# A change to a kernel

A Trainium2 kernel in Tile for eight cores. Each change is traced through the code before it is run; then its result is given, and at the end why.

## The inputs

From the reference program:

~~~python
D_MODEL = 1024
BATCH = 1
SEQ = 256
DEPTH = 1
D_FF = 2816
A_HEADS = 8
A_HEAD_DIM = 64
A_WIDTH = A_HEADS * A_HEAD_DIM
MOBA_BLOCK = 256
MOBA_TOPK = 3
Q_CHUNK = 64
G_GROUPS = 8
G_CHUNK = 128
G_WIDTH = 512
G_GROUP_DIM = G_WIDTH // G_GROUPS
IN_WIDTH = 3 * A_WIDTH + 2 * G_WIDTH
N_BRANCHES = 2
EPS = 1e-6
kernel_name = "hybrid_moba_gmlp_macaron_block"
_drawn_inputs = setup_float32
def setup_float32(seed: int = 0) -> dict:
    key = jax.random.key(0)
    ks = jax.random.split(key, 24)
    L, D = DEPTH, D_MODEL
    def w(k, shape, fan_in, mult=1.0):
        return jax.random.normal(k, shape, jnp.float32) * (mult * fan_in ** -0.5)
    def gain(k, shape):
        return 1.0 + 0.05 * jax.random.normal(k, shape, jnp.float32)
    def bias(k, shape, s=0.02):
        return s * jax.random.normal(k, shape, jnp.float32)
    return {
        "x": jax.random.normal(ks[0], (BATCH, SEQ, D), jnp.float32),
        "ffn1_norm": gain(ks[1], (L, D)),
        "ffn1_w_gate": w(ks[2], (L, D, D_FF), D),
        "ffn1_w_up": w(ks[3], (L, D, D_FF), D),
        "ffn1_w_down": w(ks[4], (L, D_FF, D), D_FF),
        "mix_norm": gain(ks[5], (L, D)),
        "w_in": w(ks[6], (L, D, IN_WIDTH), D),
        "gmlp_ln_g": gain(ks[7], (L, G_WIDTH)),
        "gmlp_ln_b": bias(ks[8], (L, G_WIDTH)),
        "gmlp_w_s": w(ks[9], (L, G_GROUPS, G_CHUNK, G_CHUNK), G_CHUNK, 0.5),
        "gmlp_b_s": 1.0 + bias(ks[10], (L, G_GROUPS, G_CHUNK), 0.05),
        "w_branch_attn": w(ks[11], (L, A_WIDTH, D), A_WIDTH),
        "w_branch_gmlp": w(ks[12], (L, G_WIDTH, D), G_WIDTH),
        "w_gate": w(ks[13], (L, D, N_BRANCHES * D), D),
        "b_gate": bias(ks[14], (L, N_BRANCHES * D)),
        "w_out": w(ks[15], (L, D, D), D),
        "ffn2_norm": gain(ks[16], (L, D)),
        "ffn2_w_gate": w(ks[17], (L, D, D_FF), D),
        "ffn2_w_up": w(ks[18], (L, D, D_FF), D),
        "ffn2_w_down": w(ks[19], (L, D_FF, D), D_FF),
        "final_norm": gain(ks[20], (D,)),
    }
def setup_float32(seed=0):
    import zlib
    import numpy as np
    out = dict(_drawn_inputs(seed))
    spreads = {}
    factors = {'gmlp_ln_g': 8.0,
     'gmlp_ln_b': 34.678,
     'gmlp_b_s': 3.592,
     'b_gate': 8.0,
     'ffn2_norm': 3.061}
    for name, (base, spread) in spreads.items():
        noise = np.random.default_rng([zlib.crc32(name.encode()), seed]).standard_normal(out[name].shape)
        drawn = base * np.exp(spread * noise) if base else spread * noise
        out[name] = __import__('jax').numpy.asarray(drawn.astype(out[name].dtype))
    for name, factor in factors.items():
        out[name] = (out[name] * factor).astype(out[name].dtype)
    return out
def setup_inputs():
    return {k: jnp.asarray(v).astype(jnp.bfloat16) for k, v in setup_float32(0).items()}
~~~

## The kernel

This version passes the check below. Lines that stand in the diff are not repeated here, as marked.

~~~python
import ml_dtypes
import numpy as np
import concourse.bass as bass
from concourse import mybir
BF = mybir.dt.bfloat16
F32 = mybir.dt.float32
I32 = mybir.dt.int32
AF = mybir.ActivationFunctionType
OP = mybir.AluOpType
AX = mybir.AxisListType
ET = mybir.EngineType
C8 = ("core_a", "core_b", "hbm")
EPS = 1e-6
P = 128
CH = (128, 128, 96)
def input_shard_spec():
    return {
        "ffn1_w_gate": (None, None, C8),
        "ffn1_w_up": (None, None, C8),
        "ffn1_w_down": (None, C8, None),
        "gmlp_ln_g": (None, C8),
        "gmlp_ln_b": (None, C8),
        "gmlp_w_s": (None, C8, None, None),
        "gmlp_b_s": (None, C8, None),
        "w_branch_attn": (None, None, C8),
        "w_branch_gmlp": (None, None, C8),
        "w_out": (None, None, C8),
        "ffn2_norm": (None, C8),
        "ffn2_w_gate": (None, None, C8),
        "ffn2_w_up": (None, None, C8),
        "ffn2_w_down": (None, None, C8),
        "final_norm": (C8,),
    }
def _consts():
    c = np.zeros((P, 400), np.float32)
    c[:, 0:128] = np.eye(P)
    for p in range(P):
        c[p, 128 + p % 16] = 0.5
    i = np.arange(P)
    c[:, 144:272] = np.where(i[None, :] <= i[:, None], 0.0, -1e30)
    c[:, 272:400] = np.where(i[None, :] >= i[:, None], 1.0, 0.0)
    return c.astype(ml_dtypes.bfloat16)
def kernel(tc, ins, outs):
    nc = tc.nc
    G = [list(range(8))]
    cst_np = _consts()
    cst1_d = nc.inline_tensor(np.ascontiguousarray(cst_np[:, 0:144]), name="cst_one")
    cst2_d = nc.inline_tensor(np.ascontiguousarray(cst_np[:, 144:400]), name="cst_two")
    with (
        tc.sbuf_pool(name="w", bufs=1) as wp,
        tc.sbuf_pool(name="s", bufs=1) as sp,
        tc.psum_pool(name="ps", bufs=8) as pp,
        tc.manual_schedule(engines={ET.PE, ET.Activation, ET.DVE, ET.SP, ET.Pool}),
    ):
        def bank(name, shape=(P, 512), dt=F32):
            return pp.tile(list(shape), dt, name=name, tag="b")
        def sb(name, shape, dt=BF):
            return sp.tile(shape, dt, name=name)
        def mm(out, lhsT, rhs, start, stop):
            nc.tensor.matmul(out, lhsT, rhs, start=start, stop=stop, skip_group_check=True)
        V, A, PL = nc.vector, nc.scalar, nc.gpsimd
        def after(ins_, on):
# ... lines 63 to 80 stand in the diff
            l = sb(name + "_l", shape, F32)
            y = sb(name + "_y", shape, F32)
            A.activation(l[:], src, AF.Ln, bias=epsc[:], scale=scale)
            A.activation(y[:], l[:], AF.Exp, scale=-0.5)
            return y
        ld = nc.sync.dma_start
        LNEXP, SILU, GELU = "natural_log_exp_and_others", "silu_and_others", "gelu_apprx_tanh_and_others"
        x_in = ins["x"][0].rearrange("(a p) d -> p a d", p=P)
        x = sb("x", [P, 2, 1024])
        c1 = sb("c1", [P, 144])
        ld(out=x[:, 0, :], in_=x_in[:, 0, :])
        A.dma_start(out=c1[:], in_=cst1_d[:, :])
        ld(out=x[:, 1, :], in_=x_in[:, 1, :])
        grow = sb("grow", [8, 128])
        A.dma_start(out=grow[:], in_=ins["ffn1_norm"][0].rearrange("(k p) -> k p", p=P))
        A.preload_act_table_set(LNEXP)
        ident, sel = c1[:, 0:128], c1[:, 128:144]
        pid = nc.partition_id()
        rows = sb("rows", [16, 128])
        V.memset(rows[:], 0.0)
# ... lines 101 to 107 stand in the diff
            for t, n in ((wg1, "ffn1_w_gate"), (wu1, "ffn1_w_up")):
                ld(out=t[:, k:k + 2, :], in_=ins[n][0, 128 * k:128 * k + 256, :].rearrange("(k p) f -> p k f", p=P))
        wd1 = wp.tile([P, 3, 1024], BF, name="wd1")
        for c in range(3):
# ... lines 112 to 157 stand in the diff
            junk = sb("junk", [P, 1024])
            junk2 = sb("junk2", [P, 1024])
# ... lines 160 to 166 stand in the diff
            g1 = sb("g1", [P, 8], F32)
# ... lines 168 to 176 stand in the diff
            A.preload_act_table_set(SILU)
            gu = [[bank(f"gu{a}{c}", (P, 2, 128)) for c in range(3)] for a in range(2)]
            def hid_mm(a, c, k, wg, wu, rhs, first, last):
# ... lines 180 to 186 stand in the diff
            dg = sb("dg", [P, 2, 128], F32)
            rxb = sb("rxb", [P, 2, 128], F32)
# ... lines 189 to 244 stand in the diff
            sq1 = sb("sq1", [P, 2, 8, 16])
            o = [bank(f"o{a}", (P, 8, 16)) for a in range(2)]
# ... lines 247 to 255 stand in the diff
                for k in range(8):
# ... lines 257 to 274 stand in the diff
            wo = wp.tile([P, 8, 128], BF, name="wo")
# ... lines 276 to 473 stand in the diff
                y_mm(1, c)
            y_out(1)
            yt = sb("yt", [P, 2], F32)
            yl = sb("yl", [P, 2], F32)
# ... lines 478 to 490 stand in the diff
~~~

## The check

Each version is built for the chip and then run in the instruction-level simulator with its race detector on. The run must end, and the outputs must be finite and agree with the reference within bounds. A version can fail by a data race, a semaphore race, a deadlock, NaN or inf, wrong values, a read of memory that it has not written, or a refusal by the build. The simulator fills memory that was never written with NaN and refuses most reads of bytes that still belong to an earlier tile. Tile gives a tile its slot at its first write; tiles of one tag take their slots in the order in which the code first writes them, while other ready work may be reordered; a deadlock over slots is found when the kernel is built.

## Change 1, to the kernel above

~~~diff
--- before.py
+++ after.py
@@ -63,18 +63,6 @@
             tc.add_manual_dep(ins_.ins, on.ins.name,
                               mybir.DependencyInfo(mybir.DependencyClass.Sync, mybir.DependencyReason.DATA),
                               reason="load order")
-        def newton(name, src, scale, eps, n):
-            v = sb(name + "_v", [P, n], F32)
-            y = sb(name + "_y", [P, n], F32)
-            t = sb(name + "_t", [P, n], F32)
-            V.tensor_scalar(v[:], src, scale, eps, OP.mult, OP.add)
-            V.tensor_scalar(y[:].bitcast(I32), v[:].bitcast(I32), -0.5, float(0x5F1FFFF9), OP.mult, OP.add)
-            c = 0.703952253
-            for b, e in ((c * 2.38924456, -c), (1.5, -0.5)):
-                V.tensor_tensor(t[:], y[:], y[:], OP.mult)
-                V.scalar_tensor_tensor(t[:], t[:], e, v[:], OP.mult, OP.mult)
-                V.scalar_tensor_tensor(y[:], t[:], b, y[:], OP.add, OP.mult)
-            return y
         epsc = sb("epsc", [P, 1], F32)
         V.memset(epsc[:], EPS)
         def lnexp(name, src, scale, shape, bias=None):
@@ -101,7 +89,9 @@
         PL.dma_start(out=rows[0:8], in_=ins["mix_norm"][0].rearrange("(k p) -> k p", p=P))
         PL.dma_start(out=rows[8:9], in_=ins["ffn2_norm"][0:1, :])
         PL.dma_start(out=rows[9:11], in_=ins["b_gate"][0].rearrange("(j f) -> j f", j=2)[:, bass.ds(pid * 128, 128)])
-        PL.dma_start(out=rows[11:12], in_=ins["gmlp_b_s"][0])
+        PL.dma_start(out=rows[11:12, 0:64], in_=ins["gmlp_ln_g"][0:1, :])
+        bsr = sb("bsr", [1, 128])
+        PL.dma_start(out=bsr[:], in_=ins["gmlp_b_s"][0])
         wg1 = wp.tile([P, 8, 352], BF, name="wg1")
         wu1 = wp.tile([P, 8, 352], BF, name="wu1")
         for k in range(0, 8, 2):
@@ -112,46 +102,55 @@
             ld(out=wd1[0:CH[c], c, :], in_=ins["ffn1_w_down"][0, 128 * c:128 * c + CH[c], :])
         xo = sb("xo", [16, 2, 1024])
         ld(out=xo[:], in_=ins["x"][0].rearrange("(a p) d -> p a d", p=P)[bass.ds(pid * 16, 16)])
+        ws = sb("ws", [P, P])
+        ld(out=ws[:], in_=ins["gmlp_w_s"][0, 0])
         c2 = sb("c2", [P, 256])
         ld(out=c2[:], in_=cst2_d[:, :])
         caus, triu = c2[:, 0:128], c2[:, 128:256]
-        ws = sb("ws", [P, P])
-        ld(out=ws[:], in_=ins["gmlp_w_s"][0, 0])
+        lnb = sb("lnb", [P, 64])
+        ld(out=lnb[:], in_=ins["gmlp_ln_b"][0:1, :].broadcast_to([P, 64]))
         win = wp.tile([P, 8, 5, 64], BF, name="win")
-        for j, src in ((3, 0), (4, 1), (2, 4), (0, 2), (1, 3)):
+        for j, src in ((2, 4), (0, 2), (1, 3), (3, 0), (4, 1)):
             ld(out=win[:, :, j, :],
                in_=ins["w_in"][0].rearrange("(k p) (j f) -> p k j f", p=P, j=5)[:, :, src, bass.ds(pid * 64, 64)])
-        r1 = [sb(f"r1{a}", [P, 1024]) for a in range(2)]
-        nT = sb("nT", [P, 2, 8, 16, 8])
+        r1 = [[sb(f"r1{a}{h}", [P, 512]) for h in range(2)] for a in range(2)]
+        nT = [sb(f"nT{a}", [P, 8, 16, 8]) for a in range(2)]
         h1o = sb("h1o", [P, 2, 8, 16], F32)
-        stA = sb("stA", [P, 8, 12], F32)
-        cA = sb("cA", [P, 2, 8, 128])
-        mA = sb("mA", [P, 2, 8, 128])
-        hA = sb("hA", [P, 2, 8, 128])
-        sqA = sb("sqA", [P, 2, 8], F32)
-        HA = sb("HA", [P, 2, 3, 8, 128])
-        yA = sb("yA", [P, 2, 8, 128])
-        ysA = sb("ysA", [P, 2, 8], F32)
-        shared = [*r1, nT, h1o, stA, cA, mA, hA, sqA, HA, yA, ysA]
+        stA = [sb(f"stA{a}", [P, 8, 6], F32) for a in range(2)]
+        cAa = sb("cAa", [64, 8, 256])
+        cAg = [sb(f"cAg{a}", [P, 8, 128]) for a in range(2)]
+        mA = [sb(f"mA{a}", [P, 8, 128]) for a in range(2)]
+        hA = [sb(f"hA{a}", [P, 8, 128]) for a in range(2)]
+        sqA = [sb(f"sqA{a}", [P, 8], F32) for a in range(2)]
+        HA = [[sb(f"HA{a}{c}", [P, 8, 128]) for c in range(3)] for a in range(2)]
+        yA = [sb(f"yA{a}", [P, 8, 128]) for a in range(2)]
+        ysA = [sb(f"ysA{a}", [P, 8], F32) for a in range(2)]
+        shared = [*r1[0], *r1[1], *nT, h1o, *stA, cAa, *cAg, *mA, *hA, *sqA, *HA[0], *HA[1], *yA, *ysA]
+        wz = sb("wz", [P, 512])
+        V.memset(wz[:], 0.0)
         ones_b = sb("ones_b", [P, P])
         V.memset(ones_b[:], 1.0 / 1024)
         ones_f = sb("ones_f", [P, P], F32)
         V.memset(ones_f[:], 1.0)
         one_c = sb("one_c", [P, 1])
         V.memset(one_c[:], 1.0)
-        wz = sb("wz", [P, 512])
-        V.memset(wz[:], 0.0)
+        one_r = sb("one_r", [1, 64])
+        V.memset(one_r[:], 1.0)
+        epl = sb("epl", [P, 1], F32)
+        V.memset(epl[:], EPS * 128)
+        lnh = sb("lnh", [P, 1], F32)
+        V.memset(lnh[:], float(np.log(0.5)))
         def warm(n, name):
             b = bank(name)
             for _ in range(n):
                 mm(b[:], wz[:, 0:128], wz[:], True, True)
-        with tc.collective(replica_groups=G, shared_outs=[t[:] for t in shared], sems=25) as cc:
+        with tc.collective(replica_groups=G, shared_outs=[t[:] for t in shared], sems=29) as cc:
             sems = iter(cc.sems)
             def bcast(out, in_, acq, **kw):
                 s = next(sems)
                 inc = cc.remote_dma_broadcast_einops(out, in_, remote_sem=s, **kw)
                 cc.wait_inc(s, inc, acquire=[acq])
-            warm(6, "wm0")
+            warm(4, "wm0")
             hT1 = sb("hT1", [P, 2, 3, 128])
             xT = sb("xT", [P, 8, 256])
             ss = sb("ss", [P, 2], F32)
@@ -160,7 +159,7 @@
             tp = [bank(f"tp{i}", (P, 4, 256), BF) for i in range(2)]
             for a in range(2):
                 for k in range(8):
-                    nc.tensor.transpose(tp[k // 4][:, k % 4, 128 * a:128 * a + 128], x[:, a, 128 * k:128 * k + 128], ident)
+                    nc.tensor.transpose(tp[k % 2][:, k // 2, 128 * a:128 * a + 128], x[:, a, 128 * k:128 * k + 128], ident)
                 if a == 0:
                     gps = bank("gps", (P, 8), BF)
                     nc.tensor.transpose(gps[:], grow[:], ident[0:8, 0:8])
@@ -168,9 +167,9 @@
             V.tensor_copy(g1[:], gps[:])
             for k in range(8):
                 if k % 2:
-                    V.tensor_scalar(xT[:, k, :], tp[k // 4][:, k % 4, :], g1[:, k:k + 1], None, OP.mult)
+                    V.tensor_scalar(xT[:, k, :], tp[k % 2][:, k // 2, :], g1[:, k:k + 1], None, OP.mult)
                 else:
-                    A.activation(xT[:, k, :], tp[k // 4][:, k % 4, :], AF.Copy, scale=g1[:, k:k + 1])
+                    A.activation(xT[:, k, :], tp[k % 2][:, k // 2, :], AF.Copy, scale=g1[:, k:k + 1])
             A.activation(junk[:], x[:, 0, :], AF.Square, accum_out=ss[:, 0:1])
             V.scalar_tensor_tensor(junk2[:], x[:, 1, :], 1.0, x[:, 1, :], OP.mult, OP.mult, accum_out=ss[:, 1:2])
             rx = lnexp("rx", ss[:], 1.0 / 1024, [P, 2])
@@ -180,7 +179,7 @@
                 m = CH[c]
                 for j, w in enumerate((wg, wu)):
                     mm(gu[a][c][0:m, j, :], w[:, k, 128 * c:128 * c + m], rhs, first and j == 0, last)
-            for k in range(4):
+            for k in range(6):
                 for a in range(2):
                     for c in range(3):
                         hid_mm(a, c, k, wg1, wu1, xT[:, k, 128 * a:128 * a + 128], k == 0, False)
@@ -189,56 +188,62 @@
             rb = bank("rb", (P, 2, 128))
             for a in range(2):
                 V.tensor_scalar(dg[:, a], ident, rx[:, a:a + 1], None, OP.mult)
-            for a in range(2):
-                mm(rb[:, a], ones_f[:], dg[:, a], True, True)
             V.tensor_copy(rxb[:], rb[:])
             gsx = sb("gsx", [P, 2, 3, 128], F32)
             sgx = sb("sgx", [P, 2, 3, 128])
             p1 = sb("p1", [P, 2, 1024])
-            def down(a):
-                for h in range(2):
-                    d = bank(f"d{a}{h}")
-                    for c in range(3):
-                        m = CH[c]
-                        mm(d[:], hT1[0:m, a, c, :], wd1[0:m, c, 512 * h:512 * h + 512], c == 0, c == 2)
-                    if h == 0:
-                        A.activation(p1[:, a, 0:512], d[:], AF.Copy, scale=rx[:, a:a + 1])
-                    else:
-                        V.tensor_scalar(p1[:, a, 512:1024], d[:], rx[:, a:a + 1], None, OP.mult)
-                bcast(r1[a][:], p1[:, a, :], r1[a][:], rearrange="R (S p) f -> S (R p) f")
+            for a in range(2):
+                for c in range(3):
+                    for k in range(6, 8):
+                        hid_mm(a, c, k, wg1, wu1, xT[:, k, 128 * a:128 * a + 128], False, k == 7)
+                    if (a, c) == (0, 0):
+                        for b in range(2):
+                            mm(rb[:, b], ones_f[:], dg[:, b], True, True)
             for a in range(2):
                 for c in range(3):
                     m = CH[c]
-                    for k in range(4, 8):
-                        hid_mm(a, c, k, wg1, wu1, xT[:, k, 128 * a:128 * a + 128], False, k == 7)
                     V.tensor_tensor(gsx[0:m, a, c], gu[a][c][0:m, 0, :], rxb[0:m, a], OP.mult)
                     A.activation(sgx[0:m, a, c], gsx[0:m, a, c], AF.Silu)
-                    V.tensor_tensor(hT1[0:m, a, c], gu[a][c][0:m, 1, :], sgx[0:m, a, c], OP.mult)
-            for a in range(2):
-                down(a)
+                    if c:
+                        V.tensor_tensor(hT1[0:CH[c - 1], a, c - 1], gu[a][c - 1][0:CH[c - 1], 1, :], sgx[0:CH[c - 1], a, c - 1], OP.mult)
+                V.tensor_tensor(hT1[0:CH[2], a, 2], gu[a][2][0:CH[2], 1, :], sgx[0:CH[2], a, 2], OP.mult)
+            ev = None
+            for a in range(2):
+                for h in range(2):
+                    d = [bank(f"d{a}{h}{i}", (P, 256)) for i in range(2)]
+                    for i in range(2):
+                        for c in range(3):
+                            m = CH[c]
+                            o_ = 512 * h + 256 * i
+                            mm(d[i][:], hT1[0:m, a, c, :], wd1[0:m, c, o_:o_ + 256], c == 0, c == 2)
+                    A.activation(p1[:, a, 512 * h:512 * h + 256], d[0][:], AF.Copy, scale=rx[:, a:a + 1])
+                    e = V.tensor_scalar(p1[:, a, 512 * h + 256:512 * h + 512], d[1][:], rx[:, a:a + 1], None, OP.mult)
+                    if (a, h) == (1, 0):
+                        ev = e
+                    bcast(r1[a][h][:], p1[:, a, 512 * h:512 * h + 512], r1[a][h][:], rearrange="R (S p) f -> S (R p) f")
             A.preload_act_table_set(LNEXP)
+            wgt = wp.tile([P, 8, 2, 128], BF, name="wgt")
+            def ld_gate(j, k):
+                return ld(out=wgt[:, k:k + 4, j, :],
+                          in_=ins["w_gate"][0, 128 * k:128 * k + 512].rearrange("(k p) (j f) -> p k j f", p=P, j=2)[:, :, j, bass.ds(pid * 128, 128)])
+            after(ld_gate(0, 0), ev)
+            ld_gate(0, 4)
             rps = bank("rps", (P, 16), BF)
             nc.tensor.transpose(rps[:], rows[:], ident[0:16, 0:16])
             cols = sb("cols", [P, 16], F32)
             V.tensor_copy(cols[:], rps[:])
             hb = sb("hb", [P, 2], F32)
             V.tensor_scalar(hb[:], cols[:, 9:11], 0.5, None, OP.mult)
-            lng = sb("lng", [P, 64])
-            lnb = sb("lnb", [P, 64])
-            PL.dma_start(out=lng[:], in_=ins["gmlp_ln_g"][0:1, :].broadcast_to([P, 64]))
-            PL.dma_start(out=lnb[:], in_=ins["gmlp_ln_b"][0:1, :].broadcast_to([P, 64]))
-            gf = sb("gf", [P, 128])
-            PL.dma_start(out=gf[:], in_=ins["final_norm"].rearrange("(o f) -> o f", o=1).broadcast_to([P, 128]))
+            g2h = sb("g2h", [P, 1], F32)
+            V.tensor_scalar(g2h[:], cols[:, 8:9], 0.5, None, OP.mult)
+            idf = sb("idf", [P, P], F32)
+            V.tensor_copy(idf[:], ident)
+            id2 = sb("id2", [P, P], F32)
+            V.tensor_scalar(id2[:], ident, 2.0, None, OP.mult)
             wsT = sb("wsT", [P, P])
             wtp = bank("wtp", (P, P), BF)
             nc.tensor.transpose(wtp[:], ws[:], ident)
             V.tensor_tensor(wsT[:], wtp[:], triu, OP.mult)
-            rwp = bank("rwp", (P, 1))
-            mm(rwp[:], wsT[:], one_c[:], True, True)
-            rw = sb("rw", [P, 1], F32)
-            V.tensor_copy(rw[:], rwp[:])
-            bc = sb("bc", [P, 64], F32)
-            V.tensor_scalar(bc[:], lnb[:], rw[:], cols[:, 11:12], OP.mult, OP.add)
             h1 = sb("h1", [P, 2, 8, 16], F32)
             h1g = sb("h1g", [P, 2, 8, 16], F32)
             n1 = sb("n1", [P, 2, 16, 8])
@@ -247,9 +252,15 @@
             for a in range(2):
                 for k in range(8):
                     mm(o[a][:, k, :], xo[:, a, 128 * k:128 * k + 128], ident[0:16, 0:16], k == 0, False)
-            for a in range(2):
-                for k in range(8):
-                    mm(o[a][:, k, :], r1[a][:, 128 * k:128 * k + 128], sel, False, True)
+            bcp = bank("bcp", (64, P))
+            mm(bcp[:], lnb[:], wsT[:], True, False)
+            mm(bcp[:], one_r[:], bsr[:], False, True)
+            bcT = sb("bcT", [P, P], F32)
+            V.tensor_copy(bcT[0:64], bcp[:])
+            gate2 = None
+            for a in range(2):
+                for k in range(8):
+                    mm(o[a][:, k, :], r1[a][k // 4][:, 128 * (k % 4):128 * (k % 4) + 128], sel, False, True)
                 A.activation(sq1[:, a], o[a][:], AF.Square)
                 V.tensor_copy(h1[:, a], o[a][:])
                 ms = bank(f"ms{a}", (P, 16))
@@ -257,18 +268,17 @@
                     mm(ms[:], ones_b[:], sq1[:, a, k, :], k == 0, k == 7)
                 V.tensor_tensor(h1g[:, a], h1[:, a], cols[:, 0:8].unsqueeze(2).to_broadcast([P, 8, 16]), OP.mult)
                 rsb = lnexp(f"rsb{a}", ms[:], 1.0, [P, 16])
-                V.tensor_tensor(n1[:, a].rearrange("p t k -> p k t"), h1g[:, a],
-                                rsb[:].unsqueeze(1).to_broadcast([P, 8, 16]), OP.mult)
-                bcast(nT[:, a].rearrange("p r t k -> p r (t k)"), n1[:, a].rearrange("p t k -> p (t k)"), nT[:, a],
+                gate2 = V.tensor_tensor(n1[:, a].rearrange("p t k -> p k t"), h1g[:, a],
+                                        rsb[:].unsqueeze(1).to_broadcast([P, 8, 16]), OP.mult)
+                bcast(nT[a][:].rearrange("p r t k -> p r (t k)"), n1[:, a].rearrange("p t k -> p (t k)"), nT[a][:],
                       repeat="R p f -> S p R f")
+                warm(2, f"wma{a}")
             A.preload_act_table_set(GELU)
             for a in range(2):
                 bcast(h1o[:, a], h1[:, a], h1o[:, a], rearrange="R p S t -> S p R t")
-            wgt = wp.tile([P, 8, 2, 128], BF, name="wgt")
-            for j in range(2):
-                for k in range(0, 8, 4):
-                    ld(out=wgt[:, k:k + 4, j, :],
-                       in_=ins["w_gate"][0, 128 * k:128 * k + 512].rearrange("(k p) (j f) -> p k j f", p=P, j=2)[:, :, j, bass.ds(pid * 128, 128)])
+            warm(3, "wmb")
+            after(ld_gate(1, 0), gate2)
+            ld_gate(1, 4)
             wb = wp.tile([P, 8, 128], BF, name="wb")
             ld(out=wb[0:64], in_=ins["w_branch_attn"][0].rearrange("(r p) f -> p r f", p=64))
             ld(out=wb[64:128], in_=ins["w_branch_gmlp"][0].rearrange("(r p) f -> p r f", p=64))
@@ -276,198 +286,245 @@
             ld(out=wo[:], in_=ins["w_out"][0].rearrange("(k p) f -> p k f", p=P))
             wg2 = wp.tile([P, 8, 352], BF, name="wg2")
             wu2 = wp.tile([P, 8, 352], BF, name="wu2")
-            for k in range(0, 8, 2):
-                for t, n in ((wg2, "ffn2_w_gate"), (wu2, "ffn2_w_up")):
-                    ld(out=t[:, k:k + 2, :], in_=ins[n][0, 128 * k:128 * k + 256, :].rearrange("(k p) f -> p k f", p=P))
-            wd2 = wp.tile([P, 8, 3, 128], BF, name="wd2")
-            for c in range(3):
-                ld(out=wd2[0:CH[c], :, c, :],
-                   in_=ins["ffn2_w_down"][0].rearrange("(r q) f -> q r f", r=8)[128 * c:128 * c + CH[c]])
+            def ld_ffn2(k):
+                return [ld(out=t[:, k:k + 2, :], in_=ins[n][0, 128 * k:128 * k + 256, :].rearrange("(k p) f -> p k f", p=P))
+                        for t, n in ((wg2, "ffn2_w_gate"), (wu2, "ffn2_w_up"))]
             def nTk(a, k):
-                return nT[:, a].rearrange("p r t k -> p (r t) k")[:, :, k]
-            nTb = nT[:].rearrange("p a r t k -> p (a r t) k")
+                return nT[a][:].rearrange("p r t k -> p (r t) k")[:, :, k]
             vt = sb("vt", [P, 2, 64])
             uv = sb("uv", [P, 2, 128], F32)
             st = sb("st", [P, 2, 6], F32)
             qT = sb("qT", [64, 256])
             kT = sb("kT", [64, 256])
-            for a in range(2):
-                z1 = bank(f"z1{a}")
-                for k in range(8):
-                    mm(z1[:, 0:192], nTk(a, k), win[:, k, 0:3, :], k == 0, k == 7)
-                A.activation(uv[:, a, 64:128], z1[:, 128:192], AF.Gelu_apprx_tanh)
-                A.activation(uv[:, a, 0:64], z1[:, 64:128], AF.Gelu_apprx_tanh)
-                V.bn_stats(st[:, a, :], uv[:, a, 64:128])
-                qk = bank(f"qk{a}", (P, 128))
-                for k in range(8):
-                    mm(qk[:], win[:, k, 3:5, :], nTk(a, k), k == 0, k == 7)
-                V.tensor_copy(kT[:, 128 * a:128 * a + 128], qk[64:128, :])
-                A.activation(qT[:, 128 * a:128 * a + 128], qk[0:64, :], AF.Copy, scale=0.125)
-                V.tensor_copy(vt[:, a, :], z1[:, 0:64])
-            bcast(stA[:], st[:].rearrange("p a s -> p (a s)"), stA[:], repeat="R p f -> S p R f")
-            gu_ = sb("gu_", [P, 2, 64], F32)
-            bu = sb("bu", [P, 2, 64], F32)
-            for a in range(2):
-                PL.tensor_tensor(gu_[:, a], uv[:, a, 0:64], lng[:], OP.mult)
-                PL.tensor_tensor(bu[:, a], uv[:, a, 0:64], bc[:], OP.mult)
-            A.preload_act_table_set(LNEXP)
-            cat = sb("cat", [P, 2, 128])
             nmx = sb("nmx", [P, 2], F32)
             rsum = sb("rsum", [P, 2], F32)
             pr = sb("pr", [P, 2, 256])
+            prn = sb("prn", [P, 2, 256])
             prT = sb("prT", [P, 2, 2, 128])
             tg = sb("tg", [P, 2, 256], F32)
+            z1, qk = [None, None], [None, None]
+            for a in range(2):
+                z1[a] = bank(f"z1{a}")
+                for k in range(8):
+                    mm(z1[a][:, 0:192], nTk(a, k), win[:, k, 0:3, :], k == 0, k == 7)
+                A.activation(uv[:, a, 64:128], z1[a][:, 128:192], AF.Gelu_apprx_tanh)
+                A.activation(uv[:, a, 0:64], z1[a][:, 64:128], AF.Gelu_apprx_tanh)
+                V.bn_stats(st[:, a, :], uv[:, a, 64:128])
+                bcast(stA[a][:], st[:, a], stA[a][:], repeat="R p f -> S p R f")
+                qk[a] = bank(f"qk{a}", (P, 128))
+                for k in range(8):
+                    mm(qk[a][:], win[:, k, 3:5, :], nTk(a, k), k == 0, k == 7)
+                V.tensor_copy(kT[:, 128 * a:128 * a + 128], qk[a][64:128, :])
+                V.tensor_scalar(qT[:, 128 * a:128 * a + 128], qk[a][0:64, :], 0.125, None, OP.mult)
+            A.preload_act_table_set(LNEXP)
             gp = [bank(f"gp{j}", (P, 256)) for j in range(2)]
-            def gate_mm(j, k0, k1):
-                for k in range(k0, k1):
-                    mm(gp[j][:], wgt[:, k, j, :], nTb[:, :, k], k == 0, k == 7)
-            for a in range(2):
+            def gate_mm(j, a):
+                for k in range(8):
+                    mm(gp[j][:, 128 * a:128 * a + 128], wgt[:, k, j, :], nTk(a, k), k == 0 and a == 0, k == 7 and a == 1)
+            s = [None, None]
+            def scores(a):
                 n = 128 * (a + 1)
-                s = bank(f"s{a}")
+                s[a] = bank(f"s{a}")
+                mm(s[a][:, 128 * a:n], ident, caus, True, False)
                 for b in range(a + 1):
-                    mm(s[:, 128 * b:128 * b + 128], qT[:, 128 * a:n], kT[:, 128 * b:128 * b + 128], b == 0, b < a)
-                mm(s[:, 128 * a:n], ident, caus, False, True)
-                V.reduce_max(nmx[:, a:a + 1], s[:, 0:n], AX.X, negate=True)
-                A.activation(pr[:, a, 0:n], s[:, 0:n], AF.Exp, bias=nmx[:, a:a + 1], accum_out=rsum[:, a:a + 1])
-            gate_mm(0, 0, 8)
+                    mm(s[a][:, 128 * b:128 * b + 128], qT[:, 128 * a:n], kT[:, 128 * b:128 * b + 128], False, b == a)
+                V.reduce_max(nmx[:, a:a + 1], s[a][:, 0:n], AX.X, negate=True)
+                A.activation(pr[:, a, 0:n], s[a][:, 0:n], AF.Exp, bias=nmx[:, a:a + 1], accum_out=rsum[:, a:a + 1])
+            scores(0)
+            gate_mm(0, 0)
+            scores(1)
+            uT = sb("uT", [64, 2, 128], F32)
+            utp = bank("utp", (64, 2, 128))
+            for a in range(2):
+                mm(utp[:, a], uv[:, a, 0:64], idf[:], True, True)
+            gate_mm(0, 1)
+            mv = sb("mv", [P, 2, 2], F32)
+            for a in range(2):
+                V.bn_aggr(mv[:, a], stA[a][:])
+            vr = lnexp("vr", mv[:, :, 1], 1.0, [P, 2])
+            cT = sb("cT", [P, 2, 128])
+            catT = sb("catT", [64, 256])
+            vh = sb("vh", [P, 2, 64])
+            tmp = sb("tmp", [64, 2, 128], F32)
             ptp = [None, None]
-            for a in range(2):
+            def probs(a):
+                n = 128 * (a + 1)
+                V.reciprocal(rsum[:, a:a + 1], rsum[:, a:a + 1])
+                V.tensor_scalar(prn[:, a, 0:n], pr[:, a, 0:n], rsum[:, a:a + 1], None, OP.mult)
                 ptp[a] = bank(f"ptp{a}", (P, 2, 128), BF)
                 for b in range(a + 1):
-                    nc.tensor.transpose(ptp[a][:, b, :], pr[:, a, 128 * b:128 * b + 128], ident)
-                V.tensor_copy(prT[:, a, 0:a + 1, :], ptp[a][:, 0:a + 1, :])
-                V.reciprocal(rsum[:, a:a + 1], rsum[:, a:a + 1])
-                if a == 0:
-                    gate_mm(1, 0, 4)
-            gate_mm(1, 4, 8)
-            mv = sb("mv", [P, 2, 2], F32)
-            for a in range(2):
-                V.bn_aggr(mv[:, a], stA[:, :, 6 * a:6 * a + 6])
-            vr = lnexp("vr", mv[:, :, 1], 1.0, [P, 2])
-            vh = sb("vh", [P, 2, 64])
-            cT = sb("cT", [P, 2, 128])
-            tmp = sb("tmp", [P, 2, 64], F32)
+                    nc.tensor.transpose(ptp[a][:, b, :], prn[:, a, 128 * b:128 * b + 128], ident)
+            for a in range(2):
+                V.tensor_copy(vt[:, a, :], z1[a][:, 0:64])
+            V.tensor_copy(uT[:], utp[:])
+            probs(0)
+            V.tensor_copy(prT[:, 0, 0:1, :], ptp[0][:, 0:1, :])
+            probs(1)
+            gate_mm(1, 0)
             for a in range(2):
                 V.tensor_scalar(vh[:, a], uv[:, a, 64:128], mv[:, a, 0:1], vr[:, a:a + 1], OP.subtract, OP.mult)
-            for a in range(2):
-                av = bank(f"av{a}", (P, 64))
+            V.tensor_copy(prT[:, 1], ptp[1][:])
+            mx = [None, None]
+            av = bank("av", (64, 2, 128))
+            for a in range(2):
+                mx[a] = bank(f"mx{a}", (64, 128))
+                mm(mx[a][:], vh[:, a], wsT[:], True, True)
+            for a in range(2):
                 for b in range(a + 1):
-                    mm(av[:], prT[:, a, b, :], vt[:, b, :], b == 0, b == a)
-                A.activation(cat[:, a, 0:64], av[:], AF.Copy, scale=rsum[:, a:a + 1])
-                mx = bank(f"mx{a}", (P, 64))
-                mm(mx[:], wsT[:], vh[:, a], True, True)
-                V.tensor_tensor(tmp[:, a], mx[:], gu_[:, a], OP.mult)
-                V.tensor_tensor(cat[:, a, 64:128], tmp[:, a], bu[:, a], OP.add)
-            for a in range(2):
-                ctp = bank(f"ctp{a}", (P, P), BF)
-                nc.tensor.transpose(ctp[:], cat[:, a, :], ident)
-                V.tensor_copy(cT[:, a, :], ctp[:])
-                bcast(cA[:, a], cT[:, a, :], cA[:, a], repeat="R p f -> S p R f")
+                    mm(av[:, a], vt[:, b, :], prT[:, a, b, :], b == 0 and a == 0, b == a)
+            A.copy(catT[:], av[:].rearrange("p a t -> p (a t)"))
+            bcast(cAa[:], catT[:], cAa[:], repeat="R p f -> S p R f")
+            gm = None
+            for a in range(2):
+                V.scalar_tensor_tensor(tmp[:, a], mx[a][:], cols[0:64, 11:12], bcT[0:64], OP.mult, OP.add)
+                gm = V.tensor_tensor(cT[64:128, a], tmp[:, a], uT[:, a], OP.mult)
+                bcast(cAg[a][64:128], cT[64:128, a], cAg[a][64:128], repeat="R p f -> S p R f")
+            gate_mm(1, 1)
             A.preload_act_table_set(SILU)
             for j in range(2):
                 A.activation(tg[:, j, :], gp[j][:], AF.Tanh, bias=hb[:, j:j + 1], scale=0.5)
-            warm(4, "wm1")
+            after(ld_ffn2(0)[0], gm)
+            ld_ffn2(2)
             m1 = sb("m1", [P, 2, 128], F32)
             m2 = sb("m2", [P, 2, 128], F32)
             mT = sb("mT", [P, 2, 128])
-            for a in range(2):
-                ya = bank(f"ya{a}", (P, 128))
+            op = [bank(f"op{a}", (P, 128)) for a in range(2)]
+            warm(4, "wm1")
+            for a in range(2):
+                mm(op[a][:], id2[:], h1o[:, a].rearrange("p r t -> p (r t)"), True, False)
+            ya = bank("ya", (P, 256))
+            for r in range(8):
+                mm(ya[:], wb[0:64, r, :], cAa[:, r, :], r == 0, r == 7)
+            V.scalar_tensor_tensor(m1[:].rearrange("p a t -> p (a t)"), tg[:, 0, :], 1.0, ya[:], OP.add, OP.mult)
+            for a in range(2):
                 yg = bank(f"yg{a}", (P, 128))
                 for r in range(8):
-                    mm(ya[:], wb[0:64, r, :], cA[0:64, a, r, :], r == 0, r == 7)
-                    mm(yg[:], wb[64:128, r, :], cA[64:128, a, r, :], r == 0, r == 7)
-                V.scalar_tensor_tensor(m1[:, a], tg[:, 0, 128 * a:128 * a + 128], 1.0, ya[:], OP.add, OP.mult)
+                    mm(yg[:], wb[64:128, r, :], cAg[a][64:128, r, :], r == 0, r == 7)
                 V.scalar_tensor_tensor(m2[:, a], tg[:, 1, 128 * a:128 * a + 128], 1.0, yg[:], OP.add, OP.mult)
-                V.tensor_tensor(mT[:, a], m1[:, a], m2[:, a], OP.add)
-                bcast(mA[:, a], mT[:, a], mA[:, a], repeat="R p f -> S p R f")
-            warm(4, "wm2")
-            id2 = sb("id2", [P, P], F32)
-            V.tensor_scalar(id2[:], ident, 2.0, None, OP.mult)
+                gt = V.tensor_tensor(mT[:, a], m1[:, a], m2[:, a], OP.add)
+                bcast(mA[a][:], mT[:, a], mA[a][:], repeat="R p f -> S p R f")
+            after(ld_ffn2(4)[0], gt)
+            ld_ffn2(6)
+            warm(5, "wm2")
             h2 = sb("h2", [P, 2, 128], F32)
             h2g = sb("h2g", [P, 2, 128])
             sq2 = sb("sq2", [P, 2, 128])
             sqc = sb("sqc", [P, 2], F32)
             h2t = sb("h2t", [P, 2, 128], F32)
-            h2tp = bank("h2tp", (P, 2, 128))
-            for a in range(2):
-                op = bank(f"op{a}", (P, 128))
+            for a in range(2):
                 for r in range(8):
-                    mm(op[:], wo[:, r, :], mA[:, a, r, :], r == 0, r == 7)
-                V.scalar_tensor_tensor(h2[:, a], op[:], 0.5, h1o[:, a].rearrange("p r t -> p (r t)"), OP.mult, OP.add)
-                V.tensor_scalar(h2g[:, a], h2[:, a], cols[:, 8:9], None, OP.mult)
-                bcast(hA[:, a], h2g[:, a], hA[:, a], repeat="R p f -> S p R f")
-                A.activation(sq2[:, a], h2[:, a], AF.Square)
+                    mm(op[a][:], wo[:, r, :], mA[a][:, r, :], False, r == 7)
+                hg = V.tensor_scalar(h2g[:, a], op[a][:], g2h[:], None, OP.mult)
+                bcast(hA[a][:], h2g[:, a], hA[a][:], repeat="R p f -> S p R f")
+                A.activation(sq2[:, a], op[a][:], AF.Square, scale=0.5)
                 sps = bank(f"sps{a}", (P, 1))
                 mm(sps[:], sq2[:, a], one_c[:], True, True)
-                A.copy(sqc[:, a:a + 1], sps[:])
-                bcast(sqA[:, a], sqc[:, a:a + 1], sqA[:, a], repeat="R p f -> S p (R f)")
-            for a in range(2):
-                mm(h2tp[:, a], h2[:, a], id2[:], True, True)
-            V.tensor_copy(h2t[:], h2tp[:])
-            warm(3, "wm3")
+                A.activation(sqc[:, a:a + 1], sps[:], AF.Identity, bias=epl[:])
+                bcast(sqA[a][:], sqc[:, a:a + 1], sqA[a][:], repeat="R p f -> S p (R f)")
+            for a in range(2):
+                A.activation(h2[:, a], op[a][:], AF.Copy, scale=0.5)
+            wd2 = wp.tile([P, 8, 3, 128], BF, name="wd2")
+            wd2_in = ins["ffn2_w_down"][0].rearrange("(r q) f -> q r f", r=8)
+            for q in range(2):
+                e = ld(out=wd2[:, 4 * q:4 * q + 4, 0:2, :],
+                       in_=wd2_in[0:256, 4 * q:4 * q + 4].rearrange("(p c) r f -> p r c f", c=2))
+                if q == 0:
+                    after(e, hg)
+            ld(out=wd2[0:96, :, 2, :], in_=wd2_in[256:352])
+            gf = sb("gf", [P, 128])
+            ld(out=gf[:], in_=ins["final_norm"].rearrange("(o f) -> o f", o=1).broadcast_to([P, 128]))
+            warm(2, "wm3")
             r2b = sb("r2b", [P, 2, 128], F32)
-            r2 = [None, None]
-            sqt = sb("sqt", [P, 2], F32)
+            r2y = sb("r2y", [P, 2], F32)
+            r2s = sb("r2s", [P, 2], F32)
+            r2t = sb("r2t", [P, 2], F32)
+            rb2 = bank("rb2", (P, 2, 128))
             def r2_chain(a):
-                V.tensor_reduce(sqt[:, a:a + 1], sqA[:, a], AX.X, OP.add)
-                r2[a] = newton(f"rc{a}", sqt[:, a:a + 1], 1.0 / 1024, EPS, 1)
-                V.tensor_scalar(dg[:, a], ident, r2[a][:], None, OP.mult)
+                v, y, t = r2s[:, a:a + 1], r2y[:, a:a + 1], r2t[:, a:a + 1]
+                yield V.tensor_reduce(v, sqA[a][:], AX.X, OP.add)
+                yield V.tensor_scalar(y.bitcast(I32), v.bitcast(I32), -0.5, float(0x5F3759DF), OP.mult, OP.add)
+                for c in (-3.0, -12.0):
+                    yield V.scalar_tensor_tensor(t, y, v, y, OP.mult, OP.mult)
+                    yield V.scalar_tensor_tensor(y, t, c, y, OP.add, OP.mult)
             def r2_mm(a):
-                rb2 = bank(f"rb2{a}", (P, 128))
-                mm(rb2[:], ones_f[:], dg[:, a], True, True)
-                V.tensor_copy(r2b[:, a], rb2[:])
+                mm(rb2[:, a], r2y[:, a:a + 1].to_broadcast([P, P]), idf[:], True, True)
+            def r2_out(a):
+                V.tensor_scalar(r2b[:, a], rb2[:, a], 2.0, None, OP.mult)
             hid = sb("hid", [P, 2, 3, 128])
             gs = sb("gs", [P, 2, 3, 128], F32)
             sg2 = sb("sg2", [P, 2, 3, 128])
             y = [None, None]
             gg = {}
+            def wcol(w, k, c):
+                return w[:, k, c:256:2] if c < 2 else w[:, k, 256:352]
             def hid2(a, c):
                 m = CH[c]
                 b = gg[a, c] = bank(f"gg{a}{c}", (P, 2, 128))
                 for j, w in enumerate((wg2, wu2)):
                     for k in range(8):
-                        mm(b[0:m, j, :], w[:, k, 128 * c:128 * c + m], hA[:, a, k, :], k == 0 and j == 0, k == 7)
-            def hid2_out(a, c):
+                        mm(b[0:m, j, :], wcol(w, k, c), hA[a][:, k, :], k == 0 and j == 0, k == 7)
+            def gs_(a, c):
                 m = CH[c]
-                b = gg[a, c]
-                V.tensor_tensor(gs[0:m, a, c], b[0:m, 0, :], r2b[0:m, a], OP.mult)
+                V.tensor_tensor(gs[0:m, a, c], gg[a, c][0:m, 0, :], r2b[0:m, a], OP.mult)
                 A.activation(sg2[0:m, a, c], gs[0:m, a, c], AF.Silu)
-                V.tensor_tensor(hid[0:m, a, c], b[0:m, 1, :], sg2[0:m, a, c], OP.mult)
-                bcast(HA[0:m, a, c], hid[0:m, a, c], HA[0:m, a, c], repeat="R p f -> S p R f")
+            def hid_(a, c):
+                m = CH[c]
+                V.tensor_tensor(hid[0:m, a, c], gg[a, c][0:m, 1, :], sg2[0:m, a, c], OP.mult)
+                bcast(HA[a][c][0:m], hid[0:m, a, c], HA[a][c][0:m], repeat="R p f -> S p R f")
             def y_mm(a, c):
                 if c == 0:
                     y[a] = bank(f"y{a}", (P, 128))
                 m = CH[c]
                 for r in range(8):
-                    mm(y[a][:], HA[0:m, a, c, r, :], wd2[0:m, r, c, :], c == 0 and r == 0, c == 2 and r == 7)
+                    mm(y[a][:], HA[a][c][0:m, r, :], wd2[0:m, r, c, :], c == 0 and r == 0, c == 2 and r == 7)
             ysq = sb("ysq", [P, 2], F32)
             yf = sb("yf", [P, 2, 128], F32)
             yg_ = sb("yg_", [P, 2, 128])
+            r2f = sb("r2f", [P, 2], F32)
             def y_out(a):
-                V.scalar_tensor_tensor(yf[:, a], y[a][:], r2[a][:], h2t[:, a], OP.mult, OP.add)
+                V.scalar_tensor_tensor(yf[:, a], y[a][:], r2f[:, a:a + 1], h2t[:, a], OP.mult, OP.add)
                 A.activation(junk[:, 0:128], yf[:, a], AF.Square, accum_out=ysq[:, a:a + 1])
                 V.tensor_tensor(yg_[:, a], yf[:, a], gf[:], OP.mult)
-                bcast(ysA[:, a], ysq[:, a:a + 1], ysA[:, a], repeat="R p f -> S p (R f)")
-                bcast(yA[:, a], yg_[:, a], yA[:, a], repeat="R p f -> S p R f")
-            r2_chain(0)
+                bcast(ysA[a][:], ysq[:, a:a + 1], ysA[a][:], repeat="R p f -> S p (R f)")
+                bcast(yA[a][:], yg_[:, a], yA[a][:], repeat="R p f -> S p R f")
+            ch0, ch1 = r2_chain(0), r2_chain(1)
+            for _ in ch0:
+                pass
             hid2(0, 0)
+            h2tp = bank("h2tp", (P, 2, 128))
+            for a in range(2):
+                mm(h2tp[:, a], h2[:, a], id2[:], True, True)
+            A.copy(h2t[:], h2tp[:])
+            hid2(0, 1)
             r2_mm(0)
-            hid2_out(0, 0)
-            hid2(0, 1)
-            hid2_out(0, 1)
-            r2_chain(1)
             hid2(0, 2)
-            hid2_out(0, 2)
             hid2(1, 0)
             r2_mm(1)
-            hid2_out(1, 0)
+            hid2(1, 1)
+            next(ch1), next(ch1)
+            r2_out(0)
+            gs_(0, 0)
+            next(ch1)
+            gs_(0, 1)
+            next(ch1)
+            hid_(0, 0)
+            next(ch1)
+            gs_(0, 2)
+            next(ch1)
+            hid_(0, 1)
+            r2_out(1)
+            hid_(0, 2)
+            V.tensor_scalar(r2f[:], r2y[:], 2.0, None, OP.mult)
+            gs_(1, 0)
             y_mm(0, 0)
-            hid2(1, 1)
-            hid2_out(1, 1)
+            hid2(1, 2)
+            gs_(1, 1)
+            hid_(1, 0)
+            gs_(1, 2)
+            hid_(1, 1)
+            hid_(1, 2)
+            A.preload_act_table_set(LNEXP)
             y_mm(0, 1)
-            hid2(1, 2)
-            hid2_out(1, 2)
-            A.preload_act_table_set(LNEXP)
             y_mm(0, 2)
             y_out(0)
             for c in range(3):
@@ -478,13 +535,11 @@
             yr = sb("yr", [P, 2], F32)
             ot = sb("ot", [P, 2, 1024])
             ov = outs[0][0].rearrange("(a p) d -> p a d", p=P)
-            lnh = sb("lnh", [P, 1], F32)
-            V.memset(lnh[:], float(np.log(0.5)))
-            for a in range(2):
-                V.tensor_reduce(yt[:, a:a + 1], ysA[:, a], AX.X, OP.add)
+            for a in range(2):
+                V.tensor_reduce(yt[:, a:a + 1], ysA[a][:], AX.X, OP.add)
                 A.activation(yl[:, a:a + 1], yt[:, a:a + 1], AF.Ln, bias=epsc[:], scale=0.25 / 1024)
                 A.activation(yr[:, a:a + 1], yl[:, a:a + 1], AF.Exp, bias=lnh[:], scale=-0.5)
-                yv = yA[:, a].rearrange("p r f -> p (r f)")
+                yv = yA[a][:].rearrange("p r f -> p (r f)")
                 for h in range(2):
                     V.tensor_scalar(ot[:, a, 512 * h:512 * h + 512], yv[:, 512 * h:512 * h + 512], yr[:, a:a + 1], None, OP.mult)
-                    (nc.sync if h == 0 else nc.sync).dma_start(out=ov[:, a, 512 * h:512 * h + 512], in_=ot[:, a, 512 * h:512 * h + 512])
+                    (nc.sync if h == 0 else A).dma_start(out=ov[:, a, 512 * h:512 * h + 512], in_=ot[:, a, 512 * h:512 * h + 512])
~~~

### Trace

1. Hunks in order.
 - `newton` is removed.
 - `rows[11:12]` now takes `gmlp_ln_g`, and the spatial bias goes to a new `bsr`.
 - Shared buffers are split into per-half tiles, and `sems` goes from 25 to 29.
 - `tp` is indexed `k % 2`, `k // 2`.
 - The first hidden loop runs 6 of 8 k-steps, and the `rb` matmuls move inside the second loop.
 - The down projection is split into 256-column banks with four `r1` broadcasts.
 - `w_gate` loads are pinned by `after`.
 - `bcp`/`bcT` replace `bc`, and attention and gMLP results are formed transposed (`catT`, `cT[64:128]`, `cAa`, `cAg`).
 - `op` accumulates 2·h1o plus the mix.
 - `r2_chain` becomes a generator, with its steps interleaved.
 - `wd2` is loaded row-interleaved.
 - The second half of the output store goes to the Activation queue.

2. Do the semaphores run out? Broadcasts: r1 4, nT 2, h1o 2, stA 2, cAa 1, cAg 2, mA 2, hA 2, sqA 2, HA 6, ysA 2, yA 2. The sum is 29, which equals `sems=29`, and every destination is in `shared`.

3. `rows[11:12, 0:64]`: the local shard of `gmlp_ln_g` is 512/8 = 64 wide, so the shape matches. `V.memset(rows[:], 0.0)` fills columns 64 to 127, so the transpose reads no unwritten bytes. `cols[0:64, 11:12]` holds the gain per feature.

4. `tp`: k=0 goes to tp0 slot 0, k=3 to tp1 slot 1, k=7 to tp1 slot 3. Both evacuation branches use the same indices. The size is 4·256·2 = 2048 bytes, one bank.

5. Banks at the hidden layer: wm0, tp0, tp1 and gps come first, then six `gu`. The wm0 and gps banks die early, leaving tp0, tp1 and six `gu` live, which is 8. `rb` needs one of the tp banks, and those end once xT is evacuated. Space alone gives no cycle.

6. Who writes `rb` before it is read? The new lines in order are:
 `rb = bank("rb", (P, 2, 128))`
 `V.tensor_scalar(dg[:, a], ident, rx[:, a:a + 1], None, OP.mult)` twice
 `V.tensor_copy(rxb[:], rb[:])`
 Only afterwards, in the loop over `a`, `c` and k = 6, 7, comes `if (a, c) == (0, 0): ... mm(rb[:, b], ones_f[:], dg[:, b], True, True)`.
 The old matmul pair between the `dg` lines and the copy is deleted. The hunk is continuous here, so no unseen line lies between.

7. Could tracked dependencies still put the matmuls first? Dependencies come from the access history as the code is traced. At the copy, `rb` has no earlier write, so there is no read-after-write edge. The matmul traced later gets at most a write-after-read edge behind the copy. Vector is also in the `manual_schedule` set. A tile gets its slot at its first write, and this read precedes any write. The copy therefore reads a tile with no data: if a bank is assigned, it holds never-written bytes or those of wm0, gps or tp. Nothing rewrites `rxb` later, yet `gsx` uses it in all six products. This is a definite read before write on every schedule.

8. Down projection: d banks are 256 columns wide. With h=1, i=1, o_ = 768 and the slice is 768:1024 of wd1. `p1[:, a, 512:1024]` is fully written before its broadcast. On the receiving side, `r1[a][k // 4]` at k=5 reads half 1, columns 128:256, which is correct.

9. `bcp`: lnb is [128, 64] and wsT is [128, 128], giving [64, 128] = b_f · rowsum_t. The second matmul has K=1 (`one_r`, `bsr`) and adds b_s[t] with start False after start True on the same bank. Both operands are bf16, and this closes.

10. gMLP: `mx[a]` is vh.T @ wsT, [64, 128]. `tmp` multiplies by the gain column and adds `bcT[0:64]`, with one PSUM input only. The product into `cT[64:128]` has both SBUF inputs starting at partition 0, so the Trainium skill's VectorE hang condition, two SBUF inputs in different quadrants, does not arise. `cAg[a][64:128]` is the only half read, matching `wb[64:128]`.

11. Scores: `caus` with start True writes only columns 128a:n. At a=1, b=0, columns 0:128 meet cleared bits and overwrite; b=1 adds. The Trainium skill's PSUM page says `first_mm` clears the whole bank's bits over the quadrants written, so this is sound. `gate_mm` likewise starts only at k=0, a=0. For `av`, the sole start is b=0, a=0; a=1 overwrites and then adds.

12. Second norm scale: sqc carries EPS·128, which over eight cores is 1024·EPS. With y near v^-0.5, the first pass gives −2y' and the second gives 16y''. The wanted value is 32·v^-0.5, which is `r2y` times 2.0. `r2_out` and `r2f` both apply 2.0.

13. Is the generator drained before its matmul? `for _ in ch0: pass` completes half 0, so `r2_mm(0)` reads written data. For half 1 the order is `hid2(1, 0)`, `r2_mm(1)`, `hid2(1, 1)`, `next(ch1), next(ch1)`. A generator body runs only at `next`, so `r2y[:, 1:2]` has no write at all when `r2_mm(1)` is traced; its first write is the second `next(ch1)`. The matmul's lhsT is then unwritten SBUF, and `r2_out(1)` copies the result. This is the same kind of fault, reached later.

14. `wd2`: rows `(p c)` put row 2p+c at [p, c], and `wcol` takes columns `c:256:2`, so hidden unit 2p+c lands on partition p in both. The tail, 256:352, is 96 rows. This closes.

15. Banks late on: gg00, h2tp, gg01, rb2, gg02, gg10 and gg11 make 7, and y0 makes 8. The gg0* banks drain before gg12, so no slot cycle appears.

16. Weighing: both faults are certain from code order. The copy from `rb` is met first, and `r2_mm(1)` is behind it. NaN in the outputs would be a consequence, while the read itself comes earlier. The builder might refuse a read of a tile without a slot, but no printed line shows such a check. The forecast is a read of memory that holds no data of its own tile, at `V.tensor_copy(rxb[:], rb[:])`.

Verdict before the run: it reads memory that it has not written, or goes out of bounds (chance of passing: 3 in 100).

### Result

The version read memory that it had not written, or went out of bounds.

~~~text
concourse.bass_interp.WorkerFailure: Worker process crashed during simulation: 1 (exit code 1), 2 (exit code 1), 3 (exit code 1), 4 (exit code 1), 5 (exit code 1), 6 (exit code 1), 7 (exit code 1), 8 (exit code 1)
Worker 1 raised RuntimeError: Attempt to read data for psum tensor rb_330 (id: 11) accessed memory that's potentially conflicting with
- tp1_214 (line 56, id: 3)
(The other workers' errors are in this exception's `raised`, and on stderr.)
~~~

## Trying a fix

Steps 6 and 7 found it: rb_330 (id: 11) is `rb`, read at its copy before any write, and tp1_214 (line 56, id: 3) is the `tp` tile holding those bytes. The copy must follow both matmuls. Step 13's `r2_mm(1)` is the same slip, so it goes behind the last `next(ch1)`.

~~~diff
--- before.py
+++ after.py
@@ -189,5 +189,4 @@
             for a in range(2):
                 V.tensor_scalar(dg[:, a], ident, rx[:, a:a + 1], None, OP.mult)
-            V.tensor_copy(rxb[:], rb[:])
             gsx = sb("gsx", [P, 2, 3, 128], F32)
             sgx = sb("sgx", [P, 2, 3, 128])
@@ -200,4 +199,5 @@
                         for b in range(2):
                             mm(rb[:, b], ones_f[:], dg[:, b], True, True)
+                        V.tensor_copy(rxb[:], rb[:])
             for a in range(2):
                 for c in range(3):
@@ -500,5 +500,4 @@
             hid2(0, 2)
             hid2(1, 0)
-            r2_mm(1)
             hid2(1, 1)
             next(ch1), next(ch1)
@@ -512,4 +511,5 @@
             gs_(0, 2)
             next(ch1)
+            r2_mm(1)
             hid_(0, 1)
             r2_out(1)
~~~

Each read now follows its writes: `rxb` is filled after both `rb` matmuls and before `gsx`, and all six steps of `ch1` precede `r2_mm(1)`, which precedes `r2_out(1)`. TensorE now waits there for Vector, but those Vector steps need only `gg00`, `gg01`, `gg02` and `rb2`, already issued, so no cycle appears. No tile or semaphore is added. What remains is a hidden second fault, in left-out lines or in the value bounds. Chance of passing: 87 in 100.

The patched version passed the check.

The run confirms that the patched version passes; it was not run on a chip. The patch cures both reads and keeps the change's structure, giving up only the early place of `r2_mm(1)`. The run did not test the `r2_mm(1)` hunks alone. The forecast's "need only `gg00`, `gg01`, `gg02` and `rb2`" is false: `ch1` also reads `sqA[1]`, and `hid_(0, 0)` reads `sg2` from Activation. Neither waits for `r2_mm(1)`.

## Why change 1 failed

The check's rule decides the case: a version can fail by a read of memory that it has not written, and the simulator refuses most reads of bytes that still belong to an earlier tile, this `V.tensor_copy` among them. The kernel before the change kept it by placing its two `rb` matmuls directly before the copy.

A chip would be harmed too (not run): `rxb` would take leftover bank bytes. The Trainium skill's PSUM page states that nothing resets PSUM data within a process.

The trace in hindsight. The forecast was right, by the right cause. Step 6 decided it, and step 7 closed the hope that tracked dependencies would reorder the copy. Recounts agree: 29 broadcasts, 2048 bytes per `tp` bank, and factors −2, 16 and then 32 in step 12. The result settles step 7's doubt about whose bytes are read, since the simulator names one of the tiles listed there. It also settles step 16's doubt: the build accepted the read and the simulator refused it. Step 13's second fault is real in the code, but the first run stopped before it. The patched version does not have it, so no run showed that fault by itself.

To carry over. When a change moves matmuls into a later loop, check that the copy reading their PSUM tile moved behind them. When a helper becomes a generator, count the `next` calls before the first reader of what it writes.
